# A change to a kernel

A Trainium2 kernel in Tile for eight cores. Each change is traced through the code before it is run; then its result is given, and at the end why.

## The inputs

From the reference program:

~~~python
D_MODEL = 1024
BATCH = 1
SEQ = 256
DEPTH = 2
GRID_W = 64
CTX_LEN = 256
HEAD_DIM = 64
D_MIX = D_MODEL
D_RWKV = D_MIX // 2
D_CONV = D_MIX // 4
D_FOURIER = D_MIX - D_RWKV - D_CONV
N_RWKV_HEADS = D_RWKV // HEAD_DIM
N_CONV_GROUPS = D_CONV // HEAD_DIM
N_FOURIER_GROUPS = D_FOURIER // HEAD_DIM
D_DECAY_LORA = 64
D_AAA_LORA = 64
D_GATE_LORA = 128
D_FF = 2816
N_EXPERTS = 8
TOP_K = 2
D_FF_EXPERT = 3584
N_DENSE = (DEPTH + 1) // 2
N_MOE = DEPTH // 2
NORM_EPS = 1e-6
GN_EPS = 64e-5
POS_BASE = 10000.0
COL_SIZES = (D_RWKV, D_RWKV, D_DECAY_LORA, D_DECAY_LORA, D_AAA_LORA, D_AAA_LORA, D_RWKV, D_GATE_LORA,
             D_CONV, D_CONV, D_CONV, D_FOURIER)
D_STATE_COLS = 2 * D_RWKV + 2 * D_DECAY_LORA + 2 * D_AAA_LORA
D_IN = 4 * D_RWKV // 2 * 1 + D_RWKV + 2 * D_DECAY_LORA + 2 * D_AAA_LORA + D_GATE_LORA + 3 * D_CONV + D_FOURIER
kernel_name = "hybrid_rwkv7_shortconv_fourier_moe_dit"
_first_inputs = setup_float32
_narrow_inputs = setup_float32
~~~

The reference program's inputs, by name, type and shape, before any split over the cores:

~~~text
x: bfloat16 [1, 256, 1024]
c: bfloat16 [1, 1024]
ctx: bfloat16 [1, 256, 1024]
c_ctx: bfloat16 [1024]
ada_w: bfloat16 [2, 1024, 6144]
ada_b: bfloat16 [2, 6144]
norm_g: bfloat16 [2, 4, 1024]
w_in: bfloat16 [2, 1024, 2944]
w_out: bfloat16 [2, 1024, 1024]
rwkv_mu: bfloat16 [2, 2, 3, 512]
rwkv_mu_w: bfloat16 [2, 2, 64]
rwkv_mu_a: bfloat16 [2, 2, 64]
rwkv_w0: bfloat16 [2, 2, 512]
rwkv_w2: bfloat16 [2, 2, 64, 512]
rwkv_a0: bfloat16 [2, 2, 512]
rwkv_a2: bfloat16 [2, 2, 64, 512]
rwkv_g2: bfloat16 [2, 128, 512]
rwkv_k_k: bfloat16 [2, 512]
rwkv_k_a: bfloat16 [2, 512]
rwkv_r_k: bfloat16 [2, 8, 64]
rwkv_gn_w: bfloat16 [2, 512]
rwkv_gn_b: bfloat16 [2, 512]
conv_w: bfloat16 [2, 3, 256]
ffn_w_gate: bfloat16 [1, 1024, 2816]
ffn_w_up: bfloat16 [1, 1024, 2816]
ffn_w_down: bfloat16 [1, 2816, 1024]
router_w: bfloat16 [1, 1024, 8]
router_b: bfloat16 [1, 8]
moe_w_gate: bfloat16 [1, 8, 1024, 3584]
moe_w_up: bfloat16 [1, 8, 1024, 3584]
moe_w_down: bfloat16 [1, 8, 3584, 1024]
~~~

## The kernel

This version passes the check below. Parts that the changes do not touch are left out, as marked.

~~~python
import contextlib
import math
import ml_dtypes
import numpy as np
from concourse import mybir
import concourse.bass as bass
A8 = ("core_a", "core_b", "hbm")
RG = [list(range(8))]
ALU = mybir.AluOpType
AF = mybir.ActivationFunctionType
BF = mybir.dt.bfloat16
F32 = mybir.dt.float32
I32 = mybir.dt.int32
EM = math.exp(-0.5)
NFF = 28
def input_shard_spec():
    return {
        "x": (None, A8, None), "ctx": (None, A8, None),
        "ada_w": (None, None, A8), "ada_b": (None, A8),
        "rwkv_mu": (None, None, None, A8),
        "rwkv_w0": (None, None, A8), "rwkv_a0": (None, None, A8),
        "rwkv_w2": (None, None, None, A8), "rwkv_a2": (None, None, None, A8),
# ... lines 23 to 28 left out
def _pos():
    q = 256
    om = 1.0 / (10000.0 ** (np.arange(q, dtype=np.float32) / q))
    def ax(n):
        a = np.arange(n, dtype=np.float32)[:, None] * om[None]
        return np.concatenate([np.sin(a), np.cos(a)], -1)
    er, ec = ax(4), ax(64)
    e = np.concatenate([np.broadcast_to(er[:, None], (4, 64, 512)), np.broadcast_to(ec[None], (4, 64, 512))], -1)
    return np.ascontiguousarray(e.reshape(256, 1024).astype(np.float32))
def _consts():
    p = np.arange(128)
    s = p % 64
    ident = np.eye(128)
    ist = np.tile(np.eye(64), (2, 1))
# ... lines 43 to 51 left out
    mk = np.zeros((128, 2, 2, 64))
# ... lines 53 to 59 left out
        same = (s[:, None] // (2 * b)) == (t[None] // (2 * b))
# ... lines 61 to 64 left out
    L = np.arange(256)
# ... lines 66 to 73 left out
    sg = np.where(p < 64, 1.0, -1.0)
    of = np.where(p < 64, 0.0, 1.0)
    f32c = np.concatenate([fold, fold4, sg[:, None], of[:, None], np.eye(128)[:, 0:8]], 1).astype(np.float32)
    D = np.arange(64)
# ... lines 78 to 90 left out
def kernel(tc, ins, outs):
    nc = tc.nc
    V, S, G, T, SY = nc.vector, nc.scalar, nc.gpsimd, nc.tensor, nc.sync
    pid = nc.partition_id()
    cb_np, offs, f32_np, dft_np, pid_np, mc_np, mf_np = _consts()
    with tc.tile_pool(name="sb", bufs=1) as pool, tc.psum_pool(name="ps", bufs=8) as pp, contextlib.ExitStack() as est:
        p0s = contextlib.ExitStack()
        scs = contextlib.ExitStack()
        p0 = p0s.enter_context(tc.tile_pool(name="p0", bufs=1, side="right"))
        scn = scs.enter_context(tc.tile_pool(name="scn", bufs=1, side="left"))
        uid = [0]
        md = {}
        def sb(shape, dt=BF, tag=None, p=pool):
            uid[0] += 1
            return p.tile(list(shape), dt, name=tag or f"t{uid[0]}", tag=tag or f"t{uid[0]}")
        def ps(cols=512, dt=F32):
            uid[0] += 1
            t = pp.tile([128, 512], F32, name=f"ps{uid[0]}", tag="ps")
            return t
        def dep(d, anchor):
            if anchor is not None:
                tc.add_manual_dep(d.ins, anchor.ins.name, mybir.DependencyInfo(mybir.DependencyClass.Sync, mybir.DependencyReason.DATA), reason="pace")
        def mm(out, lhsT, rhs, start=True, stop=True, **k):
            return T.matmul(out, lhsT, rhs, start=start, stop=stop, **k)
        def rsqrt(out, x, n, tg, P=128):
            y = sb([128, n], F32, tag=f"rsy{tg}")
            t = sb([128, n], F32, tag=f"rst{tg}")
            y_, t_ = y[0:P], t[0:P]
            V.tensor_scalar(y_.bitcast(I32), x.bitcast(I32), -0.5, float(0x5F3759DF), op0=ALU.mult, op1=ALU.add)
            for i in range(2):
                V.tensor_tensor(t_, y_, y_, op=ALU.mult)
                V.scalar_tensor_tensor(t_, in0=t_, scalar=-0.5, in1=x, op0=ALU.mult, op1=ALU.mult)
                V.scalar_tensor_tensor(out if i == 1 else y_, in0=t_, scalar=1.5, in1=y_, op0=ALU.add, op1=ALU.mult)
        EPS = sb([128, 3], F32, tag="EPS")
# ... lines 125 to 127 left out
        DMY = sb([128, 1], F32, tag="DMY")
        def table(f, src):
            return S.activation(DMY[0:1, 0:1], src, f, scale=0.0, bias=EPS[0:1, 2:3])
        def root(out, x, scale, eps, n, tg):
            t = sb([128, n], F32, tag=f"rt{tg}")
            S.activation(t[:], x, AF.Sqrt, scale=scale, bias=EPS[:, eps:eps + 1])
            V.reciprocal(out, t[:])
        R = sb([128, 512], F32, tag="R")
        xb = sb([128, 512], tag="xb", p=p0)
        POS = sb([128, 512], F32, tag="POS", p=p0)
# ... lines 138 to 145 left out
        MC = sb([128, 512], tag="MC")
        MF = sb([128, 520], F32, tag="MF")
# ... lines 148 to 153 left out
        CB = sb([128, NCB], tag="CB")
        S.dma_start(out=CB[:, 0:NC0], in_=cb_t[:, 0:NC0])
        FC = sb([128, f32_np.shape[1]], F32, tag="FC")
        S.dma_start(out=FC[:], in_=f32_t[:, :])
        S.dma_start(out=crow[0:8], in_=ins["c_ctx"].rearrange("(k p) -> k p", p=128))
        S.dma_start(out=crow[8:16], in_=ins["c"][0].rearrange("(k p) -> k p", p=128))
        ident = CB[:, offs[0]:offs[1]]
        IST = CB[:, offs[1]:offs[2]]
        SAMEH = CB[:, offs[2]:offs[3]]
        CEN = CB[:, offs[3]:offs[4]]
        NID = CB[:, offs[4]:offs[5]]
        ONE2 = CB[:, offs[5]:offs[6]]
        TRI = CB[:, offs[6]:offs[7]].rearrange("p (d e t) -> p d e t", d=2, e=2)
        MK = CB[:, offs[7]:offs[8]].rearrange("p (d e t) -> p d e t", d=2, e=2)
        ML = CB[:, offs[8]:offs[9]].rearrange("p (l d t) -> p l d t", l=6, d=2)
        CL = CB[:, offs[9]:offs[10]].rearrange("p (c b l) -> p c b l", c=2, b=2)
        FOLD, FOLD4 = FC[:, 0:128], FC[:, 128:256]
        SGN, OFF = FC[:, 256:257], FC[:, 257:258]
        ADA = [sb([128, 8, 768], tag=f"ADA{l}", p=p0) for l in range(2)]
# ... lines 173 to 175 left out
        ABR = sb([1, 2, 768], tag="ABR", p=p0)
        S.dma_start(out=ABR[:], in_=ins["ada_b"].rearrange("l f -> (l f)").rearrange("(o l f) -> o l f", o=1, l=2))
        PR = sb([32, 128], tag="PR")
        V.memset(PR[:], 0.0)
        PRC = sb([128, 32], F32, tag="PRC")
        NG = sb([64, 128], tag="NG")
        SY.dma_start(out=NG[:], in_=ins["norm_g"].rearrange("l j (k p) -> (l j k) p", p=128))
        SY.dma_start(out=PR[0:3].rearrange("j (d c) -> j d c", d=2), in_=ins["rwkv_mu"][0].rearrange("d j c -> j d c"))
        SY.dma_start(out=PR[3:6].rearrange("j (d c) -> j d c", d=2), in_=ins["rwkv_mu"][1].rearrange("d j c -> j d c"))
        SY.dma_start(out=PR[6:8], in_=ins["rwkv_mu_w"].rearrange("l d c -> l (d c)"))
        SY.dma_start(out=PR[8:10], in_=ins["rwkv_mu_a"].rearrange("l d c -> l (d c)"))
        SY.dma_start(out=PR[10:12], in_=ins["rwkv_a0"].rearrange("l d c -> l (d c)"))
# ... lines 188 to 191 left out
        SY.dma_start(out=PR[18:20, 0:64], in_=ins["rwkv_gn_w"][:, :])
        SY.dma_start(out=PR[20:22, 0:64], in_=ins["rwkv_gn_b"][:, :])
        SY.dma_start(out=PR[22:28, 64:96], in_=ins["conv_w"].rearrange("l j c -> (l j) c"))
        W0R = sb([1, 2, 128], tag="W0R")
        SY.dma_start(out=W0R[:], in_=ins["rwkv_w0"].rearrange("l d c -> (l d c)").rearrange("(o l f) -> o l f", o=1, l=2))
        ONER = sb([1, 128], tag="ONER")
        V.memset(ONER[:], 1.0)
        DFT = sb([128, 64], tag="DFT")
        PIDT = sb([128, 8], F32, tag="PIDT")
        WIN = [sb([128, 8, 896], tag="WIN")] * 2
        WLR = [sb([128, 3, 128], tag=f"WLR{l}") for l in range(2)]
        W2, A2 = [t[:, 0] for t in WLR], [t[:, 1] for t in WLR]
        G2 = [sb([128, 64], tag=f"G2{l}") for l in range(2)]
        WO = [sb([128, 8, 1024], tag="WO")] * 2
        for l in range(2):
            V.memset(WLR[l][:], 0.0)
        def load_win(l, anchor, parts=(0, 1, 2, 3, 4, 5, 6, 7, 8, 9)):
            w = ins["w_in"][l].rearrange("(k p) f -> p k f", p=128)
            t = WIN[l]
            pc = [(0, 256, 1024), (256, 64, pid * 64), (320, 64, pid * 64 + 1280), (384, 64, pid * 64 + 512),
                  (448, 64, (pid // 2) * 64 + 2688), None, (512, 128, 1792), (640, 32, pid * 32 + 2432),
                  (672, 32, pid * 32 + 1920), (704, 32, pid * 32 + 2176)]
            for i in parts:
                if i == 5:
                    for d in range(2):
                        dep(SY.dma_start(out=W2[l][64 * d:64 * d + 64, 64 * d:64 * d + 64], in_=ins["rwkv_w2"][l, d]), anchor)
                        dep(SY.dma_start(out=A2[l][64 * d:64 * d + 64, 64 * d:64 * d + 64], in_=ins["rwkv_a2"][l, d]), anchor)
                    dep(SY.dma_start(out=WLR[l][:, 2, 0:64], in_=ins["rwkv_g2"][l]), anchor)
                else:
                    o, n, c = pc[i]
                    dep(SY.dma_start(out=t[:, :, o:o + n], in_=w[:, :, c:c + n] if isinstance(c, int) else w[:, :, bass.ds(c, n)]), anchor)
        def load_wo(l, anchor):
            w = ins["w_out"][l]
            t = WO[l]
            dep(SY.dma_start(out=t[0:64], in_=w[0:512].rearrange("(r p) n -> p r n", p=64)), anchor)
            dep(SY.dma_start(out=t[64:96], in_=w[512:768].rearrange("(r p) n -> p r n", p=32)), anchor)
            dep(SY.dma_start(out=t[96:128], in_=w[768:1024].rearrange("(r p) n -> p r n", p=32)), anchor)
        FG = sb([128, 8, 352], tag="FG", p=p0)
        FU = sb([128, 8, 352], tag="FU", p=p0)
        FD = sb([128, 3, 1024], tag="FD", p=p0)
        RW = sb([128, 8, 8], tag="RW")
        RBW = sb([1, 8], tag="RBW")
        def late_loads(an):
            for hh in range(2):
                dep(SY.dma_start(out=ADA[1][:, 4 * hh:4 * hh + 4], in_=aw[1, :, 4 * hh:4 * hh + 4]), an)
            load_wo(0, an)
            dep(SY.dma_start(out=FG[:], in_=ins["ffn_w_gate"][0].rearrange("(k p) f -> p k f", p=128)), an)
            dep(SY.dma_start(out=FU[:], in_=ins["ffn_w_up"][0].rearrange("(k p) f -> p k f", p=128)), an)
            dep(SY.dma_start(out=FD[:, 0:2], in_=ins["ffn_w_down"][0, 0:256].rearrange("(k p) f -> p k f", p=128)), an)
            dep(SY.dma_start(out=FD[0:96, 2], in_=ins["ffn_w_down"][0, 256:352]), an)
            dep(SY.dma_start(out=RW[:], in_=ins["router_w"][0].rearrange("(k p) e -> p k e", p=128)), an)
            dep(SY.dma_start(out=RBW[:], in_=ins["router_b"][:, :]), an)
            dep(SY.dma_start(out=MC[:], in_=mc_t[:, :]), an)
            dep(SY.dma_start(out=MF[:], in_=mf_t[:, :]), an)
        load_win(0, None, (0, 1, 2))
        p = ps()
        mm(p[:, 96:112], crow[0:16, :], ident[0:16, 0:16])
        cc_f = sb([128, 16], F32, tag="cc_f")
        cth = sb([128, 16], F32, tag="cth")
        V.tensor_copy(cc_f[:], p[:, 96:112])
        S.activation(cth[:], cc_f[:], AF.Tanh, scale=0.5)
        csil = sb([128, 2, 8], tag="csil")
        V.tensor_scalar(cth[:], cth[:], 0.5, 0.5, op0=ALU.mult, op1=ALU.add)
        V.tensor_tensor(csil[:].rearrange("p q k -> p (q k)"), cc_f[:], cth[:], op=ALU.mult)
        NGC = sb([128, 2, 4, 8], F32, tag="NGC")
        C0 = sb([128, 10], F32, tag="C0")
        C1 = sb([128, 10], F32, tag="C1")
        A0H = sb([128, 2], F32, tag="A0H")
        KAH = sb([128, 2, 2], F32, tag="KAH")
        GNB2 = sb([128, 2], F32, tag="GNB2")
        RKB = [sb([128, 128], tag=f"RKB{l}") for l in range(2)]
        def PARAMS():
            p = ps()
            mm(p[:, 0:32], PR[0:32, :], ident[0:32, 0:32])
            mm(p[:, 32:96], NG[0:64, :], ident[0:64, 0:64])
            V.tensor_copy(PRC[:], p[:, 0:32])
            V.tensor_copy(NGC[:].rearrange("p l j k -> p (l j k)"), p[:, 32:96])
            V.tensor_scalar(C0[:], PRC[:, 0:10], SGN, OFF, op0=ALU.mult, op1=ALU.add)
            V.tensor_scalar(C1[:], C0[:], -1.0, 1.0, op0=ALU.mult, op1=ALU.add)
            V.tensor_scalar(A0H[:], PRC[:, 10:12], 0.5, None, op0=ALU.mult)
            V.tensor_scalar(KAH[:, 0], PRC[:, 14:16], 0.5, None, op0=ALU.mult)
            V.tensor_scalar(KAH[:, 1], PRC[:, 14:16], -0.5, 1.0, op0=ALU.mult, op1=ALU.add)
            V.tensor_scalar(GNB2[:], PRC[:, 20:22], 2.0, None, op0=ALU.mult)
            for l in range(2):
                V.tensor_scalar(RKB[l][:], SAMEH, PRC[:, 16 + l:17 + l], None, op0=ALU.mult)
        MODS = []
        def ada_a(l, first=None, cbk=None):
            p = ps()
            mine = sb([128, 6, 2], F32, tag=f"adam{l}")
            for b in range(6):
                for k in range(8):
                    mm(p[:, 2 * b:2 * b + 2], ADA[l][:, k, 128 * b:128 * b + 128], csil[:, :, k], start=(k == 0), stop=False)
                mm(p[:, 2 * b:2 * b + 2], ABR[0:1, l, 128 * b:128 * b + 128], ONER[0:1, 0:2], start=False, stop=True)
            V.tensor_copy(mine[:].rearrange("p b q -> p (b q)"), p[:, 0:12])
            allm = sb([128, 8, 12], F32, tag=f"adal{l}")
            outs_ = [allm[:]] + ([first[0][:]] if first else [])
            with tc.collective(replica_groups=RG, shared_outs=outs_, sems=2) as cc:
                r, r2 = cc.sems
                if first:
                    i2 = cc.remote_dma_broadcast_einops(first[0][:], first[1][:].rearrange("p k t -> p (k t)"), remote_sem=r2, repeat="R p f -> S p R f")
                inc = cc.remote_dma_broadcast_einops(allm[:], mine[:].rearrange("p b q -> p (b q)"), remote_sem=r, repeat="R p f -> S p R f")
                if cbk:
                    cbk(cc.last_trigger)
                if first:
                    PARAMS()
                    cc.wait_inc(r2, i2, acquire=[first[0][:]])
                cc.wait_inc(r, inc, acquire=[allm[:]])
            return allm, l
        def ada_b(allm, l):
            m = allm[:].rearrange("p r (b q) -> p (r b) q", q=2).rearrange("p (j k) q -> p j k q", j=6)
            S1 = sb([128, 8, 2], F32, tag=f"S1{l}")
            S2 = sb([128, 8, 2], F32, tag=f"S2{l}")
            gg = [sb([128, 8, 2], tag=f"gg{l}{i}") for i in range(2)]
            for dst, j, n in ((S1, 1, 0), (S2, 4, 2)):
                V.scalar_tensor_tensor(dst[:], in0=m[:, j], scalar=1.0, in1=NGC[:, l, n].unsqueeze(2).to_broadcast([128, 8, 2]), op0=ALU.add, op1=ALU.mult)
            GB = []
            for i, (j, n) in enumerate(((2, 1), (5, 3))):
                V.tensor_tensor(gg[i][:], m[:, j], NGC[:, l, n].unsqueeze(2).to_broadcast([128, 8, 2]), op=ALU.mult)
            return dict(S1=S1, SH1=m[:, 0], S2=S2, SH2=m[:, 3], gg=gg, l=l)
        def gate_rows(md, i, quarter=False):
            p = ps()
            l = md["l"]
# ... lines 314 to 326 left out
            return o
        def rms_rstd(src, w, fold, tg):
            sq = sb([128, 512], tag="sqj")
            ss = sb([128, 1], F32, tag=f"ss{tg}")
            S.activation(sq[:, 0:w], src, AF.Square, accum_out=ss[:])
            p = ps()
            mm(p[:, 0:1], fold, ss[:])
            r = sb([128, 1], F32, tag=f"rr{tg}")
            root(r[:], p[:, 0:1], 1.0 / 256, 0, 1, tg)
            return r
        def xn_T(w, fold, nq, tg):
            r = rms_rstd(R[:, 0:w], w, fold, tg)
            xn = md["xn"] = sb([128, 512], tag="xn")
            V.tensor_scalar(xn[:, 0:w], R[:, 0:w], r[:], None, op0=ALU.mult)
            p = ps()
            nc_ = w // 128
            pv_ = p[:, 0:w].rearrange("p (n c t) -> p c n t", n=nq, c=nc_)
            for c in range(nc_):
                mm(pv_[:, c], xn[:, 128 * c:128 * c + 128], ident)
            return p
        def allgather(out, in_):
            with tc.collective(replica_groups=RG, shared_outs=[out[:]], sems=1) as cc:
                (r,) = cc.sems
                inc = cc.remote_dma_broadcast_einops(out[:], in_[:], remote_sem=r, repeat="R p f -> S p R f")
                cc.wait_inc(r, inc, acquire=[out[:]])
        def alltoall(out, in_):
            with tc.collective(replica_groups=RG, shared_outs=[out[:]], sems=1) as cc:
                (r,) = cc.sems
                inc = cc.remote_dma_broadcast_einops(out[:], in_[:], remote_sem=r, rearrange="R p S f -> S p R f")
                cc.wait_inc(r, inc, acquire=[out[:]])
        def first_loads(an):
            load_win(0, an, (3, 4, 5))
            dep(SY.dma_start(out=CB[:, NC0:], in_=cb_t[:, NC0:]), an)
            load_win(0, an, (7, 8, 9, 6))
            dep(SY.dma_start(out=DFT[64:128], in_=dft_t[bass.ds(pid, 1)].rearrange("o a b -> (o a) b")), an)
            dep(SY.dma_start(out=PIDT[:], in_=pid_t[bass.ds(pid, 1)].rearrange("o p e -> (o p) e")), an)
        V.tensor_tensor(R[:], xb[:], POS[:], op=ALU.add)
        HS = sb([128, 8, 64], tag="HS")
        HX = sb([128, 8, 512], tag="HX")
        p = xn_T(512, FOLD, 2, "a")
        V.tensor_copy(HS[:].rearrange("p k t -> p (k t)"), p[:])
        table(AF.Exp, md["xn"][0:1, 0:1])
        md0 = ada_b(*ada_a(0, (HX, HS), first_loads))
        HT = sb([128, 8, 2, 256], tag="HT", p=p0)
        hv = HX[:].rearrange("p r (k q t) -> p k q r t", k=8, q=2)
        for k in range(8):
            for q in range(2):
# ... lines 374 to 376 left out
                else:
                    S.activation(o, hv[:, k, q], AF.Identity, scale=md0["S1"][:, k, q:q + 1], bias=md0["SH1"][:, k, q:q + 1])
        def sbs(shape, dt=BF, tag=None):
            return sb(shape, dt, tag, p=scn)
        ZT = {}
        def padded(name):
            if name not in ZT:
                t = sbs([128, 2, 257], tag=f"Z{name}")
                V.memset(t[0:64, :, 0:1], 0.0)
                V.memset(t[64:128, :, 256:257], 0.0)
                ZT[name] = t
            return ZT[name]
        def mixer(l, hrhs, hhalf, cb_first, cb_conv, more):
            last = l == 1
            lo = 256 if last else 0
            TS = slice(lo, 512)
            TW = 512 - lo
            def proj(c0, n, half=False, p=None, ks=range(8)):
                p = p or ps()
                for k in ks:
                    mm(p[0:n, lo if half else 0:512], WIN[l][:, k, c0:c0 + n], hhalf(k) if half and last else hrhs(k), start=(k == 0), stop=(k == 7))
                return p
            def fill(t, src, d, eng):
                o = t[64 * d:64 * d + 64, :, 1 - d:257 - d]
                i = src.rearrange("p (q t) -> p q t", q=2)
                return (S.copy if eng is S else eng.tensor_copy)(o, i)
            def lerp(t, col, name):
                tmp = sbs([128, 2, 256], tag="lt")
                o = sbs([128, 2, 256], tag=f"L{name}")
                V.tensor_scalar(tmp[:], t[:, :, 0:256], C0[:, col:col + 1], None, op0=ALU.mult)
                V.scalar_tensor_tensor(o[:], in0=t[:, :, 1:257], scalar=C1[:, col:col + 1], in1=tmp[:], op0=ALU.mult, op1=ALU.add)
                return o[:].rearrange("p q t -> p (q t)")
            f4 = lambda t: t[:].rearrange("p (b d v) -> p b d v", b=4, d=2)
            nq_ = 1 if last else 2
# ... lines 411 to 433 left out
            def ex_conv():
                C_ = slice(64, 96)
# ... lines 436 to 452 left out
            def ex_four():
# ... lines 454 to 460 left out
                for q in range(q0, 2):
# ... lines 462 to 468 left out
                    yield
            def tokens(src, rhs, dst, eng):
                p = ps()
                for b in range(4):
                    mm(p[:, 128 * b:128 * b + 128], src[:, 128 * b:128 * b + 128], rhs)
                (S.copy if eng is S else V.tensor_copy)(dst, f4(p))
            zw, zk, zr, za, zv = (padded(n) for n in "wkrav")
            pw, pk, pa = proj(0, 128), proj(256, 128), proj(128, 128)
            first = fill(zw, pw[0:64], 0, S)
            cb_first(first)
            fill(zw, pw[64:128], 1, V)
            lw = lerp(zw, 6 + l, "w")
            tw = sbs([128, 512], tag="tw")
            S.activation(tw[:], lw, AF.Tanh)
            fill(zk, pk[0:64], 0, S)
            fill(zk, pk[0:64], 1, V)
            ptw = ps()
            for b in range(4):
                mm(ptw[:, 128 * b:128 * b + 128], tw[:, 128 * b:128 * b + 128], W2[l], start=True, stop=False)
                mm(ptw[:, 128 * b:128 * b + 128], ONER[:], W0R[0:1, l, :], start=False, stop=True)
            pv = proj(384, 128, ks=range(0, 4))
            sgt = sbs([128, 512], F32, tag="sgt")
            S.activation(sgt[:], ptw[:], AF.Tanh, scale=0.5)
            k_ = lerp(zk, 3 * l, "k")
            kk = sbs([128, 512], tag="kk")
            V.tensor_scalar(kk[:], k_, PRC[:, 12 + l:13 + l], None, op0=ALU.mult)
            sq = sbs([128, 512], tag="ksq")
            V.tensor_tensor(sq[:], kk[:], kk[:], op=ALU.mult)
            pss = ps()
            for b in range(4):
                mm(pss[:, 2 * b:2 * b + 2], sq[:, 128 * b:128 * b + 128], ONE2)
            proj(384, 128, p=pv, ks=range(4, 8))
            sg = sbs([128, 512], tag="sg")
            V.tensor_scalar(sg[:], sgt[:], 0.5, 0.5, op0=ALU.mult, op1=ALU.add)
            fill(za, pa[0:64], 0, S)
            fill(za, pa[64:128], 1, S)
            ssc = sbs([128, 8], F32, tag="ssc")
            V.tensor_scalar(ssc[:], pss[:, 0:8], 1e-24, None, op0=ALU.max)
            cI, cE = ps(), ps()
            for b in range(4):
                for e, cx in ((0, cI), (1, cE)):
                    for d in range(2):
                        mm(cx[64 * d:64 * d + 64, 128 * b:128 * b + 128], sg[:, 128 * b + 64 * d:128 * b + 64 * d + 64], TRI[:, d, e, :])
            rn = sbs([128, 4, 2], tag="rn")
            rsqrt(rn[:].rearrange("p b d -> p (b d)"), ssc[:], 8, "k")
            la = lerp(za, 8 + l, "a")
            prn = ps()
            for b in range(4):
                for d in range(2):
                    mm(prn[64 * d:64 * d + 64, 128 * b:128 * b + 128], rn[:, b, d:d + 1].to_broadcast([128, 64]), ident)
            pa2 = ps()
            mm(pa2[:], A2[l], la)
            Wi, Wv, We = (sbs([128, 512], tag=n) for n in ("Wi", "Wv", "We"))
            S.activation(We[:], cE[:], AF.Exp, scale=-EM)
            S.activation(Wv[:], cI[:], AF.Exp, scale=EM)
            ath = sbs([128, 512], tag="ath")
            S.activation(ath[:], pa2[:], AF.Tanh, scale=0.5, bias=A0H[:, l:l + 1])
            pc = proj(640, 96, True)
            kn = sbs([128, 512], tag="kn")
            V.tensor_tensor(kn[:], kk[:], prn[:], op=ALU.mult)
            AR = sbs([128, 2, 512], tag="AR")
            V.tensor_tensor(AR[:, 0], kn[:], We[:], op=ALU.mult)
            av = sbs([128, 512], tag="av")
            V.tensor_scalar(av[:], ath[:], 0.5, 0.5, op0=ALU.mult, op1=ALU.add)
            Bt = sbs([128, 512], tag="Bt")
            V.tensor_tensor(Bt[:], kn[:], av[:], op=ALU.mult)
            V.tensor_tensor(Bt[:], Bt[:], Wv[:], op=ALU.mult)
            fill(zr, pk[64:128], 0, S)
            fill(zr, pk[64:128], 1, S)
            fill(zv, pv[0:64], 0, S)
            S.activation(Wi[:], cI[:], AF.Exp, scale=-EM)
            fill(zv, pv[0:64], 1, S)
            Dk = sbs([128, 8], F32, tag="Dk")
            cv = cI[:].rearrange("p (c t) -> p c t", t=64)
            BAR, KAR = (sbs([128, 2, 4, 2, 64], tag=n) for n in ("BAR", "KAR"))
            def pair(src, d, e):
                p = ps()
                for b in range(4):
                    for h in range(2):
                        c = 2 * b + h
                        mm(p[64 * h:64 * h + 64, 64 * b:64 * b + 64], src[64 * d:64 * d + 64, 64 * c:64 * c + 64],
                           AR[64 * d:64 * d + 64, e, 64 * c:64 * c + 64])
                return p[:, 0:256].rearrange("p (b t) -> p b t", b=4)
            mk = lambda d, e: MK[:, d, e].unsqueeze(1).to_broadcast([128, 4, 64])
            NL = [sbs([128, 2, 4, 64], tag=f"NL{i}") for i in range(6)]
            pn = [pair(Bt, d, 0) for d in range(2)]
            pg = proj(512, 128, True, ks=range(0, 4))
            for d in range(2):
                V.scalar_tensor_tensor(NL[0][:, d], in0=pn[d], scalar=-1.0, in1=ML[:, 0, d].unsqueeze(1).to_broadcast([128, 4, 64]), op0=ALU.mult, op1=ALU.mult)
            VT_, BT_, KT_ = (sbs([128, 4, 2, 64], tag=n) for n in ("Vtok", "Btok", "Ktok"))
            X = sbs([128, 4, 2, 128], tag="X")
            YS = sbs([128, 8, 2, 32], tag="YS")
# ... lines 561 to 563 left out
            gk = sbs([128, 512], tag="gk")
            gth = sbs([128, 512], tag="gth")
            G.tensor_scalar(gk[:], ath[:], KAH[:, 0, l:l + 1], KAH[:, 1, l:l + 1], op0=ALU.mult, op1=ALU.add)
            fT = out["fT"] = sbs([128, 512], tag="fT")
            def ex_keys():
                tokens(AR[:, 0], NID, X[:, :, :, 64:128], S)
                V.tensor_tensor(kp[:], k_, gk[:], op=ALU.mult)
                V.tensor_tensor(Kt[:], kp[:], Wv[:], op=ALU.mult)
                yield
                proj(512, 128, True, p=pg, ks=range(4, 8))
                S.copy(fT[64:128, TS], pv[64:128, TS])
                out["v"] = lerp(zv, 3 * l + 1, "v")
                yield
                for d in range(2):
                    V.tensor_tensor(KAR[:, d, :, 0], pair(Kt, d, 0), mk(d, 0), op=ALU.mult)
                tokens(Bt[:], ident, BT_[:], S)
                yield
                next(F4)
                tokens(out["v"], CEN, VT_[:], S)
                out["r"] = lerp(zr, 3 * l + 2, "r")
                yield
                an = S.activation(gth[:, TS], pg[:, TS], AF.Tanh, scale=0.5)
                if cb_conv:
                    cb_conv(an)
                V.tensor_tensor(AR[:, 1], out["r"], Wi[:], op=ALU.mult)
                S.activation(Dk[0:64], cv[0:64, :, 63], AF.Exp, scale=-EM)
                for c in range(8):
                    st = 3 - c if c < 4 else 11 - c
                    S.activation(Dk[64:128, st:st + 1], cv[64:128, c, 0:1], AF.Exp, scale=-EM)
                yield
                tokens(Kt[:], ident, KT_[:], S)
                yield
                p = ps()
                for b in range(4):
                    for d in range(2):
                        for h in range(2):
                            P_ = slice(64 * h, 64 * h + 64)
                            mm(p[P_, 128 * b + 64 * d:128 * b + 64 * d + 64], KAR[P_, d, b, 0, :], VT_[P_, b, d, :])
                S.copy(X[:, :, :, 0:64], f4(p))
                yield
                for d in range(2):
                    V.tensor_tensor(BAR[:, d, :, 1], pair(Bt, d, 1), mk(d, 1), op=ALU.mult)
                yield
            def ex_kar():
                for d in range(2):
                    V.tensor_tensor(KAR[:, d, :, 1], pair(Kt, d, 1), mk(d, 1), op=ALU.mult)
                yield
            F4 = ex_four()
            queue = [ex_keys(), ex_kar(), ex_gate()]
            def tick(n=1):
                for _ in range(n):
                    while queue:
                        try:
                            next(queue[0])
                            break
                        except StopIteration:
                            queue.pop(0)
# ... lines 621 to 623 left out
            UN = [(b, h, slice(64 * h, 64 * h + 64), 64 * b) for b in range(2) for h in range(2)]
# ... lines 625 to 675 left out
            UW = sbs([128, 4, 2, 128], tag="UW")
            for g in range(2):
                p = ps()
                for b in range(2):
                    for d in range(2):
                        for h in range(2):
                            P_ = slice(64 * h, 64 * h + 64)
# ... lines 683 to 685 left out
            Q, GD, SA = (sbs([128, 8, 64], tag=n) for n in ("Qs", "Gs", "SA"))
# ... lines 687 to 689 left out
            RWT = sbs([128, 8, 64], tag="RWT")
            YI = [sbs([128, 2, 2, 64], F32, tag=f"YI{q}") for q in range(2)]
# ... lines 692 to 694 left out
            with tc.manual_schedule(engines={V.engine, S.engine}):
# ... lines 696 to 710 left out
                def step(i):
                    p = ps()
                    for d in range(2):
                        O_ = slice(64 * d, 64 * d + 64)
                        mm(p[O_, 0:64], Q[O_, i, :], SA[O_, i, :])
                    V.scalar_tensor_tensor(SA[:, i + 1], in0=p[:, 0:64], scalar=Dk[:, i:i + 1], in1=GD[:, i], op0=ALU.mult, op1=ALU.add)
                def local(q):
                    yi = ps()
                    for b in range(2):
                        B = 2 * q + b
                        for d in range(2):
                            for h in range(2):
                                P_ = slice(64 * h, 64 * h + 64)
                                c = 128 * b + 64 * d
                                mm(yi[P_, c:c + 64], BAR[P_, d, B, 1, :], UW[P_, B, d, 0:64], start=True, stop=False)
                                mm(yi[P_, c:c + 64], KAR[P_, d, B, 1, :], VT_[P_, B, d, :], start=False, stop=True)
                    S.copy(YI[q][:].rearrange("p b d v -> p (b d v)"), yi[:, 0:256])
# ... lines 728 to 731 left out
                def rw(h):
                    V.tensor_tensor(RWv[:, h, bs], rp[h][:, 128 * q0:256].rearrange("p (b t) -> p b t", t=64), ARv[:, h, bs], op=ALU.add)
                yst = {}
                def read_a(q):
                    pd = [ps(), ps()]
                    for b in range(2):
                        B = 2 * q + b
                        for h in range(2):
                            for d in range(2):
                                P_, O_ = slice(64 * h, 64 * h + 64), slice(64 * d, 64 * d + 64)
                                mm(pd[d][P_, 64 * b:64 * b + 64], RWT[O_, 2 * B + h, :], SA[O_, stp(2 * B + h, d), :])
                    for d in range(2):
                        V.tensor_tensor(YI[q][:, :, d], YI[q][:, :, d], pd[d][:, 0:128].rearrange("p (b v) -> p b v", v=64), op=ALU.add)
                    yst[q] = sbs([128, 4, 64], F32, tag=("gk", "ksq")[q]), sbs([128, 4], F32, tag=f"yv{q}")
                    S.activation(yst[q][0][:], YI[q][:].rearrange("p b d v -> p (b d) v"), AF.Square)
                def read_b(q):
                    V.tensor_reduce(yst[q][1][:], yst[q][0][:], axis=mybir.AxisListType.X, op=ALU.add)
                    t = sbs([128, 4], F32, tag=f"rty{q}")
                    S.activation(t[:], yst[q][1][:], AF.Sqrt, scale=1.0 / 64, bias=EPS[:, 1:2])
                    yst[q] = t
                def read_c(q):
                    yr = sbs([128, 4], F32, tag=f"yr{q}")
                    V.reciprocal(yr[:], yst[q][:])
                    Yn = sbs([128, 4, 64], tag=f"Yn{q}")
                    V.tensor_tensor(Yn[:], YI[q][:].rearrange("p b d v -> p (b d) v"), yr[:].unsqueeze(2).to_broadcast([128, 4, 64]), op=ALU.mult)
                    yst[q] = p = ps()
                    for b in range(2):
                        for d in range(2):
                            mm(p[0:64, 128 * b:128 * b + 128], Yn[:, 2 * b + d, :], ident, start=(d == 0), stop=(d == 1))
                def read_d(q):
                    yt = sbs([64, 256], tag=f"yt{q}")
                    qs = slice(256 * q, 256 * q + 256)
                    V.scalar_tensor_tensor(yt[:], in0=yst[q][0:64, 0:256], scalar=PRC[0:64, 18 + l:19 + l], in1=out["bon"][:, qs], op0=ALU.mult, op1=ALU.add)
                    V.tensor_tensor(ysv[0:64, q], yt[:].rearrange("p (s t) -> p s t", s=8), out["gat"][:, qs].rearrange("p (s t) -> p s t", s=8), op=ALU.mult)
# ... lines 766 to 796 left out
        def resid_add(p, w, fold, GRt, tg):
            r = rms_rstd(p[:, 0:w], w, fold, tg)
            t = sb([128, 512], F32, tag="rtmp")
            V.scalar_tensor_tensor(t[:, 0:w], in0=p[:, 0:w], scalar=r[:], in1=GRt[:], op0=ALU.mult, op1=ALU.mult)
            V.tensor_tensor(R[:, 0:w], R[:, 0:w], t[:, 0:w], op=ALU.add)
        YR = sb([128, 8, 64], tag="YR")
        YS = mixer(0, lambda k: HT[:, k].rearrange("p q t -> p (q t)"), None, late_loads, lambda an: load_win(1, an), [])
# ... lines 804 to 811 left out
        def mod_half(p, Sx, SHx):
            o = HS[:].rearrange("p k (q t) -> p (k q) t", q=2)
            i = p[:].rearrange("p (k t) -> p k t", t=32)
            V.tensor_tensor(o, i, Sx.rearrange("p k q -> p (k q)").unsqueeze(2).to_broadcast([128, 16, 32]), op=ALU.mult)
            V.tensor_tensor(o, o, SHx.rearrange("p k q -> p (k q)").unsqueeze(2).to_broadcast([128, 16, 32]), op=ALU.add)
# ... lines 817 to 835 left out
        FS = sb([128, 8, 512], tag="ADA0", p=p0)
        FR = sb([128, 8, 512], tag="ADA1", p=p0)
# ... lines 838 to 852 left out
        mwa = est.enter_context(tc.tile_pool(name="mwa", bufs=1, side="right", reuse_waits="tile"))
# ... lines 854 to 856 left out
        EW = []
# ... lines 858 to 876 left out
        def quarter_rows(parts, tag):
            p = ps()
            for k in range(8):
                nq, c = k // 2, k % 2
                for i, g in enumerate(parts):
                    mm(p[32 * nq:32 * nq + 32, 128 * c:128 * c + 128], g[:, k:k + 1].to_broadcast([128, 32]), ident, start=(i == 0), stop=(i == len(parts) - 1), tile_position=(0, 32 * nq))
            o = sb([128, 256], F32, tag=tag)
            S.copy(o[:], p[:, 0:256])
            return o
# ... lines 886 to 904 left out
        def mixa1(an):
            for e in range(3):
                load_expert(e, (f"mwg{e}", mwa), (f"mwd{e}", mwa), an)
        YS = mixer(1, lambda k: h3[:, k], lambda k: h3[:, k, 1], mixa1, lambda an: load_expert(3, ("WIN", pool), ("HX", pool), an), [])
        GR11 = md["GR11"]
        BK = [pp.tile([128, 512], F32, name=f"bk{j}", tag="ps") for j in range(8)]
        bank = [0]
        def ps():
            bank[0] += 1
            return BK[bank[0] % 8]
        ZR = sb([128, 512], tag="sqj")
# ... lines 916 to 921 left out
        mfin = est.enter_context(tc.tile_pool(name="mfin", bufs=1, side="left", reuse_waits="tile"))
        def sm(shape, dt=BF, tag=None):
            return sb(shape, dt, tag, p=mfin)
# ... lines 925 to 927 left out
        bank[0] = 3
# ... lines 929 to 951 left out
        XA = sm([128, 2, 1024], tag="XA")
        RA = sm([128, 2, 4], F32, tag="RA")
        RF = sm([128, 2, 128], F32, tag="RF")
        RI = sm([32, 4], F32, tag="RI")
# ... lines 956 to 976 left out
        XF = sm([32, 8, 128], F32, tag="YT")
# ... lines 978 to 996 left out
        EQ = sm([128, 2, 2, 8], F32, tag="EQ")
        GT_ = sm([128, 2, 2, 8], F32, tag="GTc")
# ... lines 999 to 1003 left out
        OS = sm([128, 2, 8], tag="OS")
        OG = sm([128, 2, 8], tag="OG")
        V.tensor_tensor(OS[:], EQ[:, :, 0], EQ[:, :, 1], op=ALU.add)
        V.tensor_tensor(OG[:], GT_[:, :, 0], GT_[:, :, 1], op=ALU.add)
        TRS, ONS = MC[:, 0:128], MC[:, 128:256]
# ... lines 1009 to 1019 left out
        MR_ = sm([128, 2, 8], F32, tag="MRk")
# ... lines 1021 to 1024 left out
        PE_ = []
        def onehot(e):
            t = sm([128, 2, 256], tag=f"PE{e % 3}")
            for b in range(2):
                V.tensor_scalar(t[:, b], MC[:, 256:512], MR_[:, b, e:e + 1], None, op0=ALU.is_equal)
            PE_.append(t)
        onehot(0)
        onehot(1)
        HSE = [sm([128, 8, 256], tag=f"HSE{i}") for i in range(2)]
        HID = [sm([128, 4, 256], tag=f"HID{i}") for i in range(2)]
        TH = [sm([128, 256], tag=f"MTH{i}") for i in range(2)]
        UB = sm([64, 256], tag="MUB")
# ... lines 1037 to 1041 left out
        YT = sm([128, 8, 768], tag="YT")
        tn, sn, sn2, so, vo = {}, {}, {}, {}, {}
        BG, BU, BD = BK[0:2], BK[2:5], BK[5:8]
        def regs(e):
            n = T.value_load(ci[0:1, e:e + 1], min_val=1, max_val=256)
            tn[e] = T.shape_register(e)
            T.move_shape([tn[e]], [[(1, n)]])
            n = S.value_load(ci[0:1, e:e + 1], min_val=1, max_val=256)
            sn[e], sn2[e] = S.shape_register(2 * e), S.shape_register(2 * e + 1)
            S.move_shape([sn[e], sn2[e]], [[(1, n)], [(1, n), (256, 2)]])
        def gather(e):
            for i in range(4):
                t = BG[i % 2]
                for kk_ in range(2):
                    k = 2 * i + kk_
                    for b in range(2):
                        mm(t[:, 256 * kk_:256 * kk_ + 256].shape_from_register(tn[e]), XA[:, b, 128 * k:128 * k + 128],
                           PE_[e][:, b, :].shape_from_register(tn[e]), start=(b == 0), stop=(b == 1))
                S.activation(HSE[e % 2][:, 2 * i:2 * i + 2, :].shape_from_register(sn2[e]),
                             t[:].rearrange("p (a b) -> p a b", a=2).shape_from_register(sn2[e]), AF.Identity)
        def gateup(e):
            w = EW[e][0]
            h = HSE[e % 2]
            for j in range(4):
# ... lines 1066 to 1070 left out
                P_ = slice(0, 128) if j < 3 else slice(0, 64)
# ... lines 1072 to 1092 left out
        def combine_matrix():
            PO = sm([128, 2, 8], F32, tag="PO")
            PM = sm([128, 2, 2, 8], F32, tag="PM")
# ... lines 1096 to 1100 left out
            PG = sm([128, 2, 512], tag="PG")
            PX = sm([128, 2, 512], tag="PX")
# ... lines 1103 to 1111 left out
        for e in range(8):
# ... lines 1113 to 1117 left out
            if e == 0:
                PG = combine_matrix()
# ... lines 1120 to 1122 left out
        GM = sm([128, 4, 256], tag="PX")
# ... lines 1124 to 1152 left out
        OB = sm([128, 2, 128], tag="OB")
        for b in range(2):
            V.scalar_tensor_tensor(OB[:, b], in0=t[:, b], scalar=rr[:, b:b + 1], in1=RF[:, b], op0=ALU.mult, op1=ALU.add)
        OA = sm([128, 2, 8, 128], tag="HSE0")
# ... lines 1157 to 1162 left out
        SY.dma_start(out=ov[0:64], in_=oa[0:64])
        S.dma_start(out=ov[64:128], in_=oa[64:128])
~~~

## The check

Each version is built for the chip and then run in the instruction-level simulator with its race detector on. The run must end, and the outputs must be finite and agree with the reference within bounds. A version can fail by a data race, a semaphore race, a deadlock, NaN or inf, wrong values, a read of memory that it has not written, or a refusal by the build. The simulator fills memory that was never written with NaN and refuses most reads of bytes that still belong to an earlier tile. Tile gives a tile its slot at its first write; tiles of one tag take their slots in the order in which the code first writes them, while other ready work may be reordered; a deadlock over slots is found when the kernel is built.

## Change 1, to the kernel above

~~~diff
--- before.py
+++ after.py
@@ -192,8 +192,11 @@
         SY.dma_start(out=PR[18:20, 0:64], in_=ins["rwkv_gn_w"][:, :])
         SY.dma_start(out=PR[20:22, 0:64], in_=ins["rwkv_gn_b"][:, :])
         SY.dma_start(out=PR[22:28, 64:96], in_=ins["conv_w"].rearrange("l j c -> (l j) c"))
-        W0R = sb([1, 2, 128], tag="W0R")
-        SY.dma_start(out=W0R[:], in_=ins["rwkv_w0"].rearrange("l d c -> (l d c)").rearrange("(o l f) -> o l f", o=1, l=2))
+        W0Z = sb([128, 2, 128], tag="W0Z")
+        V.memset(W0Z[:], 0.0)
+        SY.dma_start(out=W0Z[0:1], in_=ins["rwkv_w0"].rearrange("l d c -> (l d c)").rearrange("(o l f) -> o l f", o=1, l=2))
+        ONEB = sb([128, 128], tag="ONEB")
+        V.memset(ONEB[:], 1.0)
         ONER = sb([1, 128], tag="ONER")
         V.memset(ONER[:], 1.0)
         DFT = sb([128, 64], tag="DFT")
@@ -256,6 +259,7 @@
         NGC = sb([128, 2, 4, 8], F32, tag="NGC")
         C0 = sb([128, 10], F32, tag="C0")
         C1 = sb([128, 10], F32, tag="C1")
+        CU = sb([128, 10], F32, tag="CU")
         A0H = sb([128, 2], F32, tag="A0H")
         KAH = sb([128, 2, 2], F32, tag="KAH")
         GNB2 = sb([128, 2], F32, tag="GNB2")
@@ -268,6 +272,7 @@
             V.tensor_copy(NGC[:].rearrange("p l j k -> p (l j k)"), p[:, 32:96])
             V.tensor_scalar(C0[:], PRC[:, 0:10], SGN, OFF, op0=ALU.mult, op1=ALU.add)
             V.tensor_scalar(C1[:], C0[:], -1.0, 1.0, op0=ALU.mult, op1=ALU.add)
+            V.tensor_scalar(CU[:], PRC[:, 0:10], -1.0, 1.0, op0=ALU.mult, op1=ALU.add)
             V.tensor_scalar(A0H[:], PRC[:, 10:12], 0.5, None, op0=ALU.mult)
             V.tensor_scalar(KAH[:, 0], PRC[:, 14:16], 0.5, None, op0=ALU.mult)
             V.tensor_scalar(KAH[:, 1], PRC[:, 14:16], -0.5, 1.0, op0=ALU.mult, op1=ALU.add)
@@ -379,6 +384,13 @@
         def sbs(shape, dt=BF, tag=None):
             return sb(shape, dt, tag, p=scn)
         ZT = {}
+        def shifted(name):
+            if name not in ZT:
+                t = sbs([128, 2, 256], tag=f"Z{name}")
+                V.memset(t[0:64, :, 0:1], 0.0)
+                V.memset(t[64:128, :, 255:256], 0.0)
+                ZT[name] = t
+            return ZT[name]
         def padded(name):
             if name not in ZT:
                 t = sbs([128, 2, 257], tag=f"Z{name}")
@@ -472,75 +484,19 @@
                 for b in range(4):
                     mm(p[:, 128 * b:128 * b + 128], src[:, 128 * b:128 * b + 128], rhs)
                 (S.copy if eng is S else V.tensor_copy)(dst, f4(p))
-            zw, zk, zr, za, zv = (padded(n) for n in "wkrav")
-            pw, pk, pa = proj(0, 128), proj(256, 128), proj(128, 128)
-            first = fill(zw, pw[0:64], 0, S)
-            cb_first(first)
-            fill(zw, pw[64:128], 1, V)
-            lw = lerp(zw, 6 + l, "w")
-            tw = sbs([128, 512], tag="tw")
-            S.activation(tw[:], lw, AF.Tanh)
-            fill(zk, pk[0:64], 0, S)
-            fill(zk, pk[0:64], 1, V)
-            ptw = ps()
-            for b in range(4):
-                mm(ptw[:, 128 * b:128 * b + 128], tw[:, 128 * b:128 * b + 128], W2[l], start=True, stop=False)
-                mm(ptw[:, 128 * b:128 * b + 128], ONER[:], W0R[0:1, l, :], start=False, stop=True)
-            pv = proj(384, 128, ks=range(0, 4))
-            sgt = sbs([128, 512], F32, tag="sgt")
-            S.activation(sgt[:], ptw[:], AF.Tanh, scale=0.5)
-            k_ = lerp(zk, 3 * l, "k")
-            kk = sbs([128, 512], tag="kk")
-            V.tensor_scalar(kk[:], k_, PRC[:, 12 + l:13 + l], None, op0=ALU.mult)
-            sq = sbs([128, 512], tag="ksq")
-            V.tensor_tensor(sq[:], kk[:], kk[:], op=ALU.mult)
-            pss = ps()
-            for b in range(4):
-                mm(pss[:, 2 * b:2 * b + 2], sq[:, 128 * b:128 * b + 128], ONE2)
-            proj(384, 128, p=pv, ks=range(4, 8))
-            sg = sbs([128, 512], tag="sg")
-            V.tensor_scalar(sg[:], sgt[:], 0.5, 0.5, op0=ALU.mult, op1=ALU.add)
-            fill(za, pa[0:64], 0, S)
-            fill(za, pa[64:128], 1, S)
-            ssc = sbs([128, 8], F32, tag="ssc")
-            V.tensor_scalar(ssc[:], pss[:, 0:8], 1e-24, None, op0=ALU.max)
-            cI, cE = ps(), ps()
-            for b in range(4):
-                for e, cx in ((0, cI), (1, cE)):
-                    for d in range(2):
-                        mm(cx[64 * d:64 * d + 64, 128 * b:128 * b + 128], sg[:, 128 * b + 64 * d:128 * b + 64 * d + 64], TRI[:, d, e, :])
-            rn = sbs([128, 4, 2], tag="rn")
-            rsqrt(rn[:].rearrange("p b d -> p (b d)"), ssc[:], 8, "k")
-            la = lerp(za, 8 + l, "a")
-            prn = ps()
-            for b in range(4):
+            zw, za = shifted("w"), shifted("a")
+            zk, zr, zv = (padded(n) for n in "krv")
+            mk = lambda d, e: MK[:, d, e].unsqueeze(1).to_broadcast([128, 4, 64])
+            NL = [sbs([128, 2, 4, 64], tag=f"NL{i}") for i in range(6)]
+            Dk = sbs([128, 8], F32, tag="Dk")
+            BAR, KAR = (sbs([128, 2, 4, 2, 64], tag=n) for n in ("BAR", "KAR"))
+            def sfill(t, src, col):
+                r_ = None
                 for d in range(2):
-                    mm(prn[64 * d:64 * d + 64, 128 * b:128 * b + 128], rn[:, b, d:d + 1].to_broadcast([128, 64]), ident)
-            pa2 = ps()
-            mm(pa2[:], A2[l], la)
-            Wi, Wv, We = (sbs([128, 512], tag=n) for n in ("Wi", "Wv", "We"))
-            S.activation(We[:], cE[:], AF.Exp, scale=-EM)
-            S.activation(Wv[:], cI[:], AF.Exp, scale=EM)
-            ath = sbs([128, 512], tag="ath")
-            S.activation(ath[:], pa2[:], AF.Tanh, scale=0.5, bias=A0H[:, l:l + 1])
-            pc = proj(640, 96, True)
-            kn = sbs([128, 512], tag="kn")
-            V.tensor_tensor(kn[:], kk[:], prn[:], op=ALU.mult)
-            AR = sbs([128, 2, 512], tag="AR")
-            V.tensor_tensor(AR[:, 0], kn[:], We[:], op=ALU.mult)
-            av = sbs([128, 512], tag="av")
-            V.tensor_scalar(av[:], ath[:], 0.5, 0.5, op0=ALU.mult, op1=ALU.add)
-            Bt = sbs([128, 512], tag="Bt")
-            V.tensor_tensor(Bt[:], kn[:], av[:], op=ALU.mult)
-            V.tensor_tensor(Bt[:], Bt[:], Wv[:], op=ALU.mult)
-            fill(zr, pk[64:128], 0, S)
-            fill(zr, pk[64:128], 1, S)
-            fill(zv, pv[0:64], 0, S)
-            S.activation(Wi[:], cI[:], AF.Exp, scale=-EM)
-            fill(zv, pv[0:64], 1, S)
-            Dk = sbs([128, 8], F32, tag="Dk")
-            cv = cI[:].rearrange("p (c t) -> p c t", t=64)
-            BAR, KAR = (sbs([128, 2, 4, 2, 64], tag=n) for n in ("BAR", "KAR"))
+                    i = src[64 * d:64 * d + 64].rearrange("p (q t) -> p q t", q=2)
+                    x = S.activation(t[64 * d:64 * d + 64, :, 1 - d:256 - d], i[:, :, d:255 + d], AF.Identity, scale=PRC[64 * d:64 * d + 64, col:col + 1])
+                    r_ = r_ or x
+                return r_
             def pair(src, d, e):
                 p = ps()
                 for b in range(4):
@@ -549,21 +505,91 @@
                         mm(p[64 * h:64 * h + 64, 64 * b:64 * b + 64], src[64 * d:64 * d + 64, 64 * c:64 * c + 64],
                            AR[64 * d:64 * d + 64, e, 64 * c:64 * c + 64])
                 return p[:, 0:256].rearrange("p (b t) -> p b t", b=4)
-            mk = lambda d, e: MK[:, d, e].unsqueeze(1).to_broadcast([128, 4, 64])
-            NL = [sbs([128, 2, 4, 64], tag=f"NL{i}") for i in range(6)]
-            pn = [pair(Bt, d, 0) for d in range(2)]
-            pg = proj(512, 128, True, ks=range(0, 4))
-            for d in range(2):
-                V.scalar_tensor_tensor(NL[0][:, d], in0=pn[d], scalar=-1.0, in1=ML[:, 0, d].unsqueeze(1).to_broadcast([128, 4, 64]), op0=ALU.mult, op1=ALU.mult)
+            fl = lambda t: t[:].rearrange("p q t -> p (q t)")
+            Wi, Wv, We = (sbs([128, 512], tag=n) for n in ("Wi", "Wv", "We"))
+            AR = sbs([128, 2, 512], tag="AR")
+            with tc.manual_schedule(engines={V.engine, S.engine, G.engine, T.engine}):
+                ptw = ps()
+                mm(ptw[:].rearrange("p (b c) -> p b c", b=4), ONEB[:], W0Z[:, l].unsqueeze(1).to_broadcast([128, 4, 128]), start=True, stop=False)
+                pw, pk, pa = proj(0, 128), proj(256, 128), proj(128, 128, ks=range(0, 4))
+                first = sfill(zw, pw, 6 + l)
+                cb_first(first)
+                lw = sbs([128, 512], tag="Lw")
+                V.scalar_tensor_tensor(lw[:], in0=pw[:], scalar=CU[:, 6 + l:7 + l], in1=fl(zw), op0=ALU.mult, op1=ALU.add)
+                fk = fill(zk, pk[0:64], 0, S)
+                fk1 = fill(zk, pk[0:64], 1, V)
+                tc.declare_no_dep(fk1.ins, fk.ins, reason="disjoint partitions")
+                tw = sbs([128, 512], tag="tw")
+                S.activation(tw[:], lw[:], AF.Tanh)
+                for b in range(4):
+                    mm(ptw[:, 128 * b:128 * b + 128], tw[:, 128 * b:128 * b + 128], W2[l], start=False, stop=(b == 3))
+                proj(128, 128, p=pa, ks=range(4, 8))
+                pv = proj(384, 128, ks=range(0, 4))
+                k_ = lerp(zk, 3 * l, "k")
+                kk = sbs([128, 512], tag="kk")
+                V.tensor_scalar(kk[:], k_, PRC[:, 12 + l:13 + l], None, op0=ALU.mult)
+                sgt = sbs([128, 512], F32, tag="sgt")
+                S.activation(sgt[:], ptw[:], AF.Tanh, scale=0.5)
+                sq = sbs([128, 512], tag="ksq")
+                V.tensor_tensor(sq[:], kk[:], kk[:], op=ALU.mult)
+                sg = sbs([128, 512], tag="sg")
+                V.tensor_scalar(sg[:], sgt[:], 0.5, 0.5, op0=ALU.mult, op1=ALU.add)
+                pss = ps()
+                for b in range(4):
+                    mm(pss[:, 2 * b:2 * b + 2], sq[:, 128 * b:128 * b + 128], ONE2)
+                proj(384, 128, p=pv, ks=range(4, 8))
+                sfill(za, pa, 8 + l)
+                ua, la = sbs([128, 512], tag="lt"), sbs([128, 512], tag="La")
+                S.activation(ua[:], pa[:], AF.Identity, scale=CU[:, 8 + l:9 + l])
+                G.tensor_tensor(la[:], ua[:], fl(za), op=ALU.add)
+                ssc = sbs([128, 8], F32, tag="ssc")
+                V.tensor_scalar(ssc[:], pss[:, 0:8], 1e-24, None, op0=ALU.max)
+                rn = sbs([128, 4, 2], tag="rn")
+                rsqrt(rn[:].rearrange("p b d -> p (b d)"), ssc[:], 8, "k")
+                cI, cE = ps(), ps()
+                for e, cx in ((1, cE), (0, cI)):
+                    for b in range(4):
+                        for d in range(2):
+                            mm(cx[64 * d:64 * d + 64, 128 * b:128 * b + 128], sg[:, 128 * b + 64 * d:128 * b + 64 * d + 64], TRI[:, d, e, :])
+                cv = cI[:].rearrange("p (c t) -> p c t", t=64)
+                fill(zv, pv[0:64], 0, S)
+                fill(zv, pv[0:64], 1, S)
+                S.activation(We[:], cE[:], AF.Exp, scale=-EM)
+                S.activation(Wv[:], cI[:], AF.Exp, scale=EM)
+                pc = proj(640, 96, True, ks=range(0, 4))
+                prn = ps()
+                for b in range(4):
+                    for d in range(2):
+                        mm(prn[64 * d:64 * d + 64, 128 * b:128 * b + 128], rn[:, b, d:d + 1].to_broadcast([128, 64]), ident)
+                pa2 = ps()
+                mm(pa2[:], A2[l], la[:])
+                ath = sbs([128, 512], tag="ath")
+                S.activation(ath[:], pa2[:], AF.Tanh, scale=0.5, bias=A0H[:, l:l + 1])
+                proj(640, 96, True, p=pc, ks=range(4, 8))
+                kn = sbs([128, 512], tag="kn")
+                V.tensor_tensor(kn[:], kk[:], prn[:], op=ALU.mult)
+                V.tensor_tensor(AR[:, 0], kn[:], We[:], op=ALU.mult)
+                av = sbs([128, 512], tag="av")
+                V.tensor_scalar(av[:], ath[:], 0.5, 0.5, op0=ALU.mult, op1=ALU.add)
+                Bt = sbs([128, 512], tag="Bt")
+                V.tensor_tensor(Bt[:], kn[:], av[:], op=ALU.mult)
+                V.tensor_tensor(Bt[:], Bt[:], Wv[:], op=ALU.mult)
+                gk = sbs([128, 512], tag="gk")
+                G.tensor_scalar(gk[:], ath[:], KAH[:, 0, l:l + 1], KAH[:, 1, l:l + 1], op0=ALU.mult, op1=ALU.add)
+                pn = [pair(Bt, d, 0) for d in range(2)]
+                pg = proj(512, 128, True, ks=range(0, 4))
+                for d in range(2):
+                    V.scalar_tensor_tensor(NL[0][:, d], in0=pn[d], scalar=-1.0, in1=ML[:, 0, d].unsqueeze(1).to_broadcast([128, 4, 64]), op0=ALU.mult, op1=ALU.mult)
+            fill(zr, pk[64:128], 0, S)
+            fill(zr, pk[64:128], 1, S)
+            S.activation(Wi[:], cI[:], AF.Exp, scale=-EM)
             VT_, BT_, KT_ = (sbs([128, 4, 2, 64], tag=n) for n in ("Vtok", "Btok", "Ktok"))
             X = sbs([128, 4, 2, 128], tag="X")
             YS = sbs([128, 8, 2, 32], tag="YS")
             ysv = YS[:].rearrange("p s q t -> p q s t")
             kp = sbs([128, 512], tag="kp")
             Kt = sbs([128, 512], tag="Kt")
-            gk = sbs([128, 512], tag="gk")
             gth = sbs([128, 512], tag="gth")
-            G.tensor_scalar(gk[:], ath[:], KAH[:, 0, l:l + 1], KAH[:, 1, l:l + 1], op0=ALU.mult, op1=ALU.add)
             fT = out["fT"] = sbs([128, 512], tag="fT")
             def ex_keys():
                 tokens(AR[:, 0], NID, X[:, :, :, 64:128], S)
~~~

### Trace

1. The diff, hunk by hunk.
   - Setup: `W0R` [1,2,128] becomes `W0Z` [128,2,128], zeroed, with row 0 filled by DMA. `ONEB` [128,128] of ones is new.
   - Params: `CU` [128,10] F32 is new and is written in `PARAMS`.
   - `shifted(name)`: a 256-wide tile under tag `Z{name}` with zeroed edge columns.
   - Mixer head: rewritten under `tc.manual_schedule` for V, S, G and T. `w` and `a` use `sfill`, `k`, `r` and `v` keep `padded`. The bias of `ptw` becomes one matmul. `pa` and `pc` are split by `ks`. `la` is formed on G. One `tc.declare_no_dep(fk1.ins, fk.ins, ...)` is added.
   - Tail: the `zr` fills and `Wi` follow the block, and `gk` moves into it.

2. Setup bytes. `V.memset(W0Z[:], 0.0)` precedes the DMA into `W0Z[0:1]`, and Tile tracks that overlap. `ONEB` is fully written. `W0R` had [1,2,128] bf16, and a one-partition tile reserves 512 B on every partition. `W0Z` reserves the same 512 B. `ONEB` adds 256 B and `CU` 64 B with its padding, so growth is small and no sum is needed.

3. Does the `ptw` bias come out the same? `ONEB[:]` is the stationary operand, and the moving one is `W0Z[:, l].unsqueeze(1).to_broadcast([128, 4, 128])`. The contraction over 128 partitions gives 1·w0 plus 127 zeros, in every row, for b=0..3. Output is 512 fp32, one bank. `start=True` clears that bank's bits and sets all 512 columns. The four `tw` matmuls then use `start=False` and add, at columns 0, 128, 256 and 384. Only b=3 sets stop, and the Trainium skill says in its PSUM page that the last flag has no effect on the hardware. The values agree with the old pair of matmuls per b.

4. Is the shift arithmetic unchanged? In the old `lerp`, C0 is mu below partition 64 and 1-mu above it. For d=0 the data sit at columns 1..256, so o[t] = (1-mu)x[t] + mu·x[t-1]. For d=1 they sit at 0..255, so o[t] = (1-mu)x[t] + mu·x[t+1]. New d=0: columns 1:256 take mu·x[0:255], and column 0 is zero. New d=1: columns 0:255 take mu·x[1:256], and column 255 is zero. Then `CU` = 1-mu multiplies `pw`, and `zw` is added. The results agree at t=0, t=128 and t=255. In layer 1 the cached tile's edge columns are not touched by `sfill`, so they stay zero. `CU` is written in `PARAMS`, before the mixer.

5. Operand legality. `lw` has one PSUM input and one SBUF input on V. `ua` is made by S out of PSUM, so `G.tensor_tensor(la[:], ua[:], fl(za), ...)` sees SBUF only, as does `gk`. The scale `PRC[64*d:64*d+64, col:col+1]` starts on the same partition as its data. No operand breaks a rule.

6. Can the fixed order on four engines close a cycle?
   - T: bias, pw, pk, half of pa, `tw` matmuls, rest of pa, half of pv, pss, rest of pv, cE, cI, half of pc, prn, pa2, rest of pc, pn, pg.
   - S: two sfills, fk, tw, sgt, sfill za, ua, zv fills, We, Wv, ath.
   - V: lw, fk1, the `k` lerp, kk, sq, sg, ssc, rn, kn, and on.
   - `tw` needs lw, which needs the sfills, which need pw. `sg` needs sgt, cE needs sg, prn needs rn from pss, and pa2 needs la from G. Each wait points backwards in these lists.

   Banks: ptw, pw, pk, pa, pv, pss, cE, cI make eight. pc can then take the bank of pw, released by lw. prn and pa2 fit in those of ptw, pa or pss. The two pn and pg follow after cE, prn or pa2 are read. At the end pk, pv, cI, pc, two pn and pg are live, which is seven. No wait is closed on itself.

7. Tag `lt`: the `k` lerp's `tmp`, then `ua`, then later lerps and `ex_conv`'s `hc`. All are 1024 B. `ua` waits for the V read of `tmp`, and the next `tmp` waits for G's read of `ua`. `Lw` and `La` keep their sizes. `NL`, `Dk`, `BAR`, `KAR` are only named earlier; slots come at first write.

8. The declared independence.
   `fk = fill(zk, pk[0:64], 0, S)`
   `fk1 = fill(zk, pk[0:64], 1, V)`
   `tc.declare_no_dep(fk1.ins, fk.ins, reason="disjoint partitions")`
   Are the writes disjoint? `fk` writes `zk[0:64, :, 1:257]` and `fk1` writes `zk[64:128, :, 0:256]`, so yes in SBUF. The reads are not disjoint: both take `pk[0:64]`, all 512 columns of one bank, quadrants 0 and 1, one on ScalarE and the other on VectorE. The Trainium skill's PSUM page states that any two different engines on one bank and quadrant at once collide, reads against reads included, and that software must order them. Tile's same-bank serialisation is a dependency of exactly this pair, and the declaration names the pair of instructions, not the tensor `zk`.

9. Does anything else order the pair? On V, `fk1` follows lw. lw waits for both `sfill` writes on S, which precede `fk`, so that gives no wait on `fk`'s completion. `fk1` needs pk from T, and so does `fk`. `tw` comes after `fk` on S, but V meets a `tw`-dependent wait only at `sg`, after `fk1`. So no printed wait separates them.

10. Can they overlap in time? pk finishes eight 512-column matmuls after pw, about 1.7 µs at the warm rate. Two sfills of 510 elements take over 1 µs from pw's end, so `fk` may start when pk ends. lw takes over 0.5 µs after the sfills, so `fk1` starts near that same time. Each copy streams 512 elements for about half a microsecond. An overlap is likely even by rough timing, in both layers.

11. Other S and V pairs on one bank (sfill and lw on `pw`, `sfill(za)` and `ua` on `pa`) are either dependent through data or on one engine. `zv` fills are both on S.

12. Weighing. Values, slots and operand rules close. What remains is the two-engine read of `pk[0:64]` whose ordering the added declaration takes away, on a bank rule that counts two reads. The remaining doubt is whether the declaration also removes the bank dependency or only the `zk` one; the printed lines name the whole pair. The forecast is a PSUM bank conflict between `fk` and `fk1`, met first in layer 0.

Verdict before the run: it fails with a data race (chance of passing: 37 in 100).

### Result

The version failed with a data race.

~~~text
concourse.bass_interp.WorkerRaceCondition: Worker process crashed during simulation: 1 (exit code 1), 2 (exit code 1), 3 (exit code 1), 4 (exit code 1), 5 (exit code 1), 6 (exit code 1), 7 (exit code 1), 8 (exit code 1)
Worker 1 raised bass_rust.PsumBankConflict: PSUM bank conflict (core 0): DVE READ(ps85_386) and the earlier Activation READ(ps85_386) both use PSUM bank 5, partitions 0-31, and nothing orders them: the earlier instruction is Activation instruction #20 and engine DVE is only synchronized with Activation instructions through #19. Two engines may not access one 2048-byte PSUM bank within the same 32-partition quadrant at the same time, reads included and whether or not their bytes overlap (here partitions 0-63 on Activation and 0-63 on DVE): the bank is one single-ported RAM per partition and the [cut]
Prior Instruction I-417 : ACT TensorCopy wait:S[PE_88]>=79 out=[dt.bfloat16@Zk_351_set+1:[[514, 64], [257, 2], [1, 256]]] in=[dt.float32@ps85_386_set:[[512, 64], [1, 512]]]  update:S[Activation_88]++1 layer=timed_kernel
Current Instruction I-418 : DVE TensorCopy wait:S[PE_88]>=79 out=[dt.bfloat16@Zk_351_set+32896:[[514, 64], [257, 2], [1, 256]]] in=[dt.float32@ps85_386_set:[[512, 64], [1, 512]]]  update:S[DVE_88]++1 layer=timed_kernel
Prior Instruction Traceback:
File "kernel.py", line 829, in kernel
YS = mixer(0, lambda k: HT[:, k].rearrange("p q t -> p (q t)"), None, late_loads, lambda an: load_win(1, an), [])
File "kernel.py", line 519, in mixer
fk = fill(zk, pk[0:64], 0, S)
~~~

## Trying a fix

Step 8 found this fault. The message's ps85_386 is `pk`, in PSUM bank 5; I-417 is `fk` on Activation and I-418 is `fk1` on DVE. Both wait only for PE_88 at 79, and DVE is synchronized with Activation through #19 while `fk` is #20. The repair removes `tc.declare_no_dep`, restoring the bank order.

~~~diff
--- before.py
+++ after.py
@@ -517,7 +517,6 @@
                 lw = sbs([128, 512], tag="Lw")
                 V.scalar_tensor_tensor(lw[:], in0=pw[:], scalar=CU[:, 6 + l:7 + l], in1=fl(zw), op0=ALU.mult, op1=ALU.add)
-                fk = fill(zk, pk[0:64], 0, S)
-                fk1 = fill(zk, pk[0:64], 1, V)
-                tc.declare_no_dep(fk1.ins, fk.ins, reason="disjoint partitions")
+                fill(zk, pk[0:64], 0, S)
+                fill(zk, pk[0:64], 1, V)
                 tw = sbs([128, 512], tag="tw")
                 S.activation(tw[:], lw[:], AF.Tanh)
~~~

Without the declaration, Tile again orders the two reads of `pk` by bank: the V copy waits for the S copy. On S that copy waits only for `pk` and the two `sfill` writes, so the added wait closes no cycle in the fixed order, and no tile or byte is added. The remaining risk is a second fault later in the rewritten head, such as the split `pa` and `pc` groups, which the run never reached. Chance of passing: 87 in 100.

The patched version passed the check.

The pass confirms that restoring the bank order suffices here and that no second fault follows in the rewritten head, though the patched version was not run on a chip. The patch cures the fault and gives up any overlap of the two `pk` copies. No other printed place needs it. The forecast's "waits only for `pk` and the two `sfill` writes" is false in layer 1: `ZT` caches `zk`, so the S copy also waits for layer 0's `lerp` reads.

## Why change 1 failed

The Trainium skill's PSUM page gives the deciding rule: two different engines may not use one bank and 32-partition quadrant at once, reads included. Before the change the same two fills stood without a declaration, and Tile's same-bank tracking ordered them.

A run on a chip would be harmed if the reads overlapped: the page measured ScalarE-read against VectorE-read raising `PSUM_COLLISION`, with wrong data. This kernel was not run on a chip.

The trace in hindsight. The forecast was right. Steps 8 and 9 decided it: one bank, two engines, and no other wait.

Step 10 is an estimate, not run, and the failure does not rest on it: the message reports that nothing orders the reads. The result settles step 12's doubt whether the declaration also removes the bank dependency: it does.

To carry over. When a change declares two instructions on different engines independent because their outputs are disjoint, check every PSUM access of both, inputs too: two accesses to one PSUM bank and quadrant still need an order, even two reads or accesses to disjoint bytes.
